# A change to a kernel

A Trainium2 kernel in raw Bass. Each change is traced through the code before it is run; then its result is given, and at the end why.

## The inputs

From the reference program:

~~~python
D_MODEL = 1024
BATCH = 1
SEQ = 512
DEPTH = 1
D_MIX = D_MODEL
ATT_WIDTH = D_MIX // 2
POOL_WIDTH = D_MIX - ATT_WIDTH
HEAD_DIM = 64
N_HEADS = ATT_WIDTH // HEAD_DIM
IDX_HEADS = 4
IDX_DIM = 64
IDX_ROPE_DIM = 32
INDEX_TOPK = 256
POOL_WINDOWS = (2, 4, 8, 16)
N_POOL_GROUPS = len(POOL_WINDOWS)
POOL_CH = POOL_WIDTH // N_POOL_GROUPS
D_FF = 2816
ROPE_THETA = 10000.0
NORM_EPS = 1e-6
Q_BLOCK = 128
IN_SPLITS = (ATT_WIDTH, ATT_WIDTH, ATT_WIDTH, IDX_HEADS * IDX_DIM, IDX_DIM, IDX_HEADS, POOL_WIDTH)
IN_COLS = sum(IN_SPLITS)
GRID_W = 64
CTX_LEN = 256
A_HEADS = 8
A_KV_HEADS = 2
A_GROUPS = A_HEADS // A_KV_HEADS
B_HEADS = 8
B_KV_HEADS = 2
B_GROUPS = B_HEADS // B_KV_HEADS
WINDOW = 128
BLOCK = 128
CONV_WIDTH = 3
LN_EPS = 1e-5
QK_EPS = 1e-6
N_MOD = 6
DEEPNORM_ALPHA = (2.0 * DEPTH) ** 0.25
DEEPNORM_BETA = (8.0 * DEPTH) ** -0.25
OFF_QA = 0
OFF_KA = OFF_QA + A_HEADS * HEAD_DIM
OFF_VA = OFF_KA + A_KV_HEADS * HEAD_DIM
OFF_QB = OFF_VA + A_KV_HEADS * HEAD_DIM
def setup_inputs(seed=0):
    out = dict(first_inputs(seed))
    for name, value in second_inputs(seed + 1).items():
        if name != "x":
            out[name + "_2"] = value
    return out
def setup_inputs(seed=0):
    import zlib
    import numpy as np
    out = dict(_drawn_inputs(seed))
    spreads = {}
    factors = {'ffn1_norm': 4.541,
     'mix_norm': 3.858,
     'q_norm': 8.0,
     'k_norm': 8.0,
     'ffn2_norm': 7.579,
     'ctx_2': 8.0,
     'c_ctx_2': 4.854,
     'b_mod_2': 6.121,
     'b_in_2': 8.0,
     'attn_sink_2': 8.0,
     'q_norm_g_2': 8.0,
     'k_norm_g_2': 8.0,
     'w_branch_a_2': 2.715,
     'w_branch_b_2': 3.194,
     'ln1_b_2': 2.873,
     'conv_b_2': 8.0,
     'ln2_b_2': 2.851}
    for name, (base, spread) in spreads.items():
        noise = np.random.default_rng([zlib.crc32(name.encode()), seed]).standard_normal(out[name].shape)
        drawn = base * np.exp(spread * noise) if base else spread * noise
        out[name] = jnp.asarray(drawn.astype(out[name].dtype))
    for name, factor in factors.items():
        out[name] = (out[name] * factor).astype(out[name].dtype)
    return out
~~~

## The kernel

This version passes the check below. Parts that the changes do not touch are left out, as marked.

~~~python
from contextlib import ExitStack
import numpy as np
import concourse.bass as bass
from concourse import mybir
F32 = mybir.dt.float32
F32R = mybir.dt.float32r
I32 = mybir.dt.int32
ALU = mybir.AluOpType
ACT = mybir.ActivationFunctionType
AX_X = mybir.AxisListType.X
P = 128
D = 1024
S = 512
KT = D // P
ST = S // P
# ... lines 16 to 20 left out
DH = 64
NH = 8
ATT = NH * DH
# ... lines 24 to 39 left out
SLOTS = 4
SLAB = 8 * P
# ... lines 42 to 62 left out
    before = np.where(col >= row, np.float32(0), neg)
    after = np.where(col <= row, np.float32(0), neg)
# ... lines 65 to 70 left out
        for where, half in parts:
# ... lines 72 to 84 left out
        self.engine, self.sem, self.n, self.links = engine, sem, 0, 0
# ... lines 86 to 111 left out
def _build(nc, t, stack):
    stages = []
    def stage(name, slabs, width, sources):
        base = sum(s["slabs"] for s in stages)
        dmas = len(sources(0, 0))
        raw = sum(s["slabs"] // SLOTS * s["dmas"] for s in stages)
        stages.append(dict(name=name, slabs=slabs, width=width, sources=sources, base=base,
                           dmas=dmas, raw=raw, its=slabs // SLOTS))
# ... lines 120 to 152 left out
    stage_of = {s["name"]: s for s in stages}
# ... lines 154 to 177 left out
    actH = at("actH", ("act", 0), KT * S, F32R)
    actL = at("actL", ("act", KT * S), KT * S, F32R)
    hidH = at("hidH", ("hid", 0), KT * S, F32R)
    hidL = at("hidL", ("hid", KT * S), KT * S, F32R)
    raw = sb("raw", SLOTS * SLAB)
    wH = sb("wH", SLOTS * SLAB, F32R)
    region("low", SLOTS * SLAB)
    wL = at("wL", ("low", 0), SLOTS * SLAB, F32R)
# ... lines 186 to 190 left out
    gain0 = sb("gain0", KT)
# ... lines 192 to 224 left out
    ident = cv("ident")
# ... lines 226 to 232 left out
    xnat = at("xnat", ("hid", 0), ST * D)
    vec_rows = at("vec_rows", ("hid", ST * D), 4 * P)
# ... lines 235 to 238 left out
    ctx_nat = at("ctx_nat", ("kv", 0), CT * D)
# ... lines 240 to 252 left out
    k1 = at("k1", ("hid", KT * S), ST * ATT)
# ... lines 254 to 277 left out
    dev = at("dev", ("free", 10 * S), 2 * S)
    ln2_gB = at("ln2_gB", ("kv", 0), D)
    ln2_bB = at("ln2_bB", ("kv", D), D)
    out_nat = at("out_nat", ("free", 8 * S), ST * D)
    aff = at("aff", ("free", 8 * S), 2 * HS)
    ps = stack.enter_context(nc.psum_tensor("ps", [P, 8, 512], F32))
# ... lines 284 to 289 stand in the diff
    v_late = sem("v_late")
    raw_in = [sem(f"raw_in{j}") for j in range(SLOTS)]
    mod_in = [sem(f"mod_in{q}") for q in range(2)]
    cleared = sem("cleared")
    hi_ready = sem("hi_ready")
    lo_ready = sem("lo_ready")
    slab_done = sem("slab_done")
    drained_v, drained_a = sem("drained_v"), sem("drained_a")
    v_step, a_step, p_step = sem("v_step"), sem("a_step"), sem("p_step")
    vec_T, cols_ready = sem("vec_T"), sem("cols_ready")
    gain_in, gain_T, gain_ready = sem("gain_in"), sem("gain_T"), sem("gain_ready")
    xT = sem("xT")
    act_hi = sem("act_hi")
    act_ready = sem("act_ready")
# ... lines 304 to 381 left out
    TURNED_FOR = {0: 6, NH: 8, 2 * NH: 10, 3 * NH: 12, 4 * NH: len(TURNS2)}
    ACC_TOTAL = [KT, 2 * KT, 3 * KT, 5 * KT, 6 * KT]
    MOD_FIRST = {("f1", 2): 4, ("f2", 0): 7, ("f2", 1): 11}
    CTX_SUMS = {("f1_down0", 1, 0): 0, ("f1_up1", 0, 0): 1, ("f1_up1", 2, 0): 2, ("f1_down1", 0, 1): 3}
    ACT_BEFORE = {"f1": 0, "f2": 2 * KT, "f3": 5 * KT}
    SILU_BEFORE = {f"f{a}_up{n}": NF * (a - 1) + f0 for a in (1, 2) for n, (f0, _) in enumerate(PARTS)}
# ... lines 388 to 393 stand in the diff
    TILE_TURN = {NH * q - 4: q for q in range(1, ST)}
    POOL_AT = {1: 0, 3: 1, 8: 2, 12: 3}
    POOL_BANK = (5, 7, 5, 5)
    PICK_AT = range(2, 22, 2)
    EARLY_TURN = {27: 0, 28: 1, 29: 2, 30: 3}
    AT1_BANK = (5, 6, 3, 1)
# ... lines 400 to 411 left out
    def tile(buf, n, w=S):
        return buf[:, bass.ds(n * w, w)]
    def bank(b, w=512, first=0):
        return ps[:, b, first:first + w]
# ... lines 416 to 418 left out
        src = ps[own, TURN_BANK[n], :].rearrange("p (m s) -> p m s", m=2 if what == "c" else 4)
# ... lines 420 to 427 left out
        src = ps[own, TURN_BANK[n], :]
# ... lines 429 to 433 left out
    def out_block(n):
        return out_nat[:, (n % ST) * D + (n // ST) * 512:][:, 0:512]
    block = stack.enter_context(nc.Block())
    def rotate(E, link, v, tmp, heads, groups, half, cos, sin, last=None):
# ... lines 438 to 459 left out
        return src[:, q * ATT:(q + 1) * ATT].rearrange("p (h d) -> p h d", h=NH)
    def rotated(E, link, src, n, q, tmp):
        rotate(E, link, heads(src, q), tmp[:].rearrange("p (h d) -> p h d", h=NH), NH, 1, DH // 2,
               gained(n, 0, q), gained(n, 1, q))
    def times_scale(E, src, scales, q):
        return E.tensor_tensor(heads(src, q), heads(src, q),
# ... lines 466 to 475 stand in the diff
            for c, src in st["sources"](i, j):
                k, n = src.shape[1], src.shape[2]
                dst = raw[:, j * SLAB + c * P:j * SLAB + c * P + k * n].rearrange("p (k n) -> p k n", k=k)
                sp.dma_start(dst, src).then_inc(raw_in[j], 16)
        def slabs(st, first, end):
            def body(i):
                for j in range(SLOTS):
                    slab(st, i, j)
            loop(sp, first, end, body)
# ... lines 485 to 491 stand in the diff
                for name, src in vec_sources[1:]:
                    g, first, n = VEC[name]
                    sp.dma_start(vec_rows[first:first + n, g * P:(g + 1) * P],
                                 src.rearrange("(r c) -> r c", c=P)).then_inc(vec_in, 16)
            if st["name"] == "q":
                sp.wait_ge(mod_cols, 7)
                sp.wait_ge(slab_done, stage_of["idx"]["base"])
                sp.dma_start(pool_w[:].rearrange("c (g d) -> c g d", g=4),
                             t["pool_w"][0].rearrange("g c d -> c g d")).then_inc(misc_in, 16)
            if st["name"] == "f2_up2":
                sp.wait_ge(mod_cols, 12)
                sp.dma_start(bias2[:], t["b_in_2"][0:1, 0:1536].broadcast_to([P, 1536])).then_inc(bias_in, 16)
            if st["name"] == "f3_up1":
                sp.wait_ge(slab_done, stage_of["f3_up0"]["base"])
                sp.dma_start(ln2_gB[:], t["ln2_g_2"].broadcast_to([P, D])).then_inc(gb_in, 16)
                sp.dma_start(ln2_bB[:], t["ln2_b_2"].broadcast_to([P, D])).then_inc(gb_in, 16)
            slabs(st, begun, st["its"])
        for n in range(2 * ST):
            q, half = n // 2, n % 2
            sp.wait_ge(fin_v, n + 1)
            sp.dma_start(t["out"][0, q * P:(q + 1) * P, half * 512:(half + 1) * 512],
                         out_nat[:, q * D + half * 512:q * D + half * 512 + 512]).then_inc(stored, 16)
        sp.wait_ge(stored, 16 * 2 * ST)
    @block.gpsimd
    def _(pool):
        nc.gpsimd.memset(vec_rows[:], 0.0).then_inc(cleared, 1)
        nc.gpsimd.memset(ones[:], 1.0 / D).then_inc(cleared, 1)
# ... lines 519 to 522 left out
        def lows(st, i, then=None, slots=range(SLOTS)):
            for j in slots:
                a, w = j * SLAB, st["width"]
                for n, b in enumerate((a, a + w // 2)):
                    pool.wait_ge(hi_ready, i * 8 + ((st["base"] + j) * 2 + n + 1))
                    nc.gpsimd.tensor_tensor(wL[:, b:b + w // 2], raw[:, b:b + w // 2], wH[:, b:b + w // 2].bitcast(F32),
                                            ALU.subtract).then_inc(lo_ready, 1)
                if then:
                    then(j)
# ... lines 532 to 534 left out
        def pooling(g):
# ... lines 536 to 549 left out
            link(G.tensor_tensor(head, head, u[:, 0:w - 1], ALU.subtract))
            link(G.tensor_tensor(src, src, inv_w[:, g:g + 1].broadcast_to([P, S]), ALU.mult))
            link(G.tensor_tensor(u, src, u, ALU.subtract))
            G.tensor_copy(u[:, 0:w - 1], head).then_inc(pooled, 1)
            pool.wait_ge(pooled, g + 1)
        def key_turned(q):
            pool.wait_ge(qk_sq, q + 1)
            rotated(G, link, k1, 1, q, sq)
        def key_scaled(q):
            pool.wait_ge(k_scaled, 1)
            times_scale(G, k1, k_scale, q).then_inc(k_rot, 1)
        def zero_halves(buf, w, done):
            heads = buf[:].rearrange("p (a b s) -> p a b s", b=2, s=w)
            G.memset(heads[upper, :, 0, :], 0.0).then_inc(done, 1)
            G.memset(heads[lower, :, 1, :], 0.0).then_inc(done, 1)
            pool.wait_ge(done, 2)
        def normal_low(n):
            half, k = n // KT, n % KT
            pool.wait_ge(shifted, n + 1)
            pool.wait_ge(act_hi, 4 * KT + n + 1)
            G.tensor_tensor(half_of(actL, k, half), aff[:, (n % 2) * HS:][:, 0:HS], half_of(actH, k, half).bitcast(F32),
                            ALU.subtract).then_inc(act_low, 1)
        for st in stages:
# ... lines 573 to 587 left out
            else:
                if st["name"] == "merge":
                    pool.wait_ge(q2_rot, 1)
                    pool.wait_ge(lo_ready, (st["base"]) * 2)
# ... lines 592 to 594 left out
                if st["name"] == "idx":
                    pool.wait_ge(slab_done, stage_of["ctxkv"]["base"])
                    pool.wait_ge(lo_ready, st["base"] * 2)
                    zero_halves(qiT, S, qi_zero)
                if st["name"] == "pool":
                    pool.wait_ge(slab_done, stage_of["idx"]["base"])
                    pool.wait_ge(lo_ready, st["base"] * 2)
# ... lines 602 to 615 left out
    def _(pe):
        def product(out, a, b, first, last):
            return nc.tensor.matmul(out, a, b, start=first, stop=last)
        def split_product(out, wh, wl, xh, xl, first, last):
            product(out, wh, xh, first, False)
            product(out, wh, xl, False, False)
            return product(out, wl, xh, False, last)
# ... lines 623 to 627 left out
        def spread_rows(n, b=5):
            pe.wait_ge(rn_ready, n + 1)
            for q in range(ST):
                mm = product(bank(b, P, q * P), rn[:, q:q + 1].broadcast_to([P, P]), ident, True, True)
            mm.then_inc(row_bcast, 1)
        def feature_tiles(name, opH, opL, ready, K=KT, drained=drained_v, after=None, late=None, peel=0, during=None, tail=None,
                          first=None, paired=False):
            st = stage_of[name]
            def body(i, js=range(SLOTS)):
                for j in js:
                    pe.wait_ge(lo_ready, (i * 4 + (st["base"] + j + 1)) * 2)
                    pe.wait_ge(drained, i * 4 + (drain_base[name] + j - 3))
                    for k in range(K):
# ... lines 641 to 643 left out
                        mm = split_product(bank(j), wH[:, a:a + P], wL[:, a:a + P],
# ... lines 645 to 649 left out
                    mm.then_inc(slab_done, 1)
# ... lines 651 to 656 left out
            for i in range(peel):
                if i == 0 and first:
                    first()
                elif i == 0 and paired:
                    slab_pair(name, ready, K, after=after)
                    body(0, range(2, SLOTS))
# ... lines 663 to 667 left out
        def slab_pair(name, ready, K, after=None):
            st, d0 = stage_of[name], drain_base[name]
            for ks in (range(K - 1), (K - 1,)):
                for j in range(2):
                    for k in ks:
                        if k == 0:
                            pe.wait_ge(lo_ready, (st["base"] + j + 1) * 2)
# ... lines 675 to 678 left out
                        mm = split_product(bank(j), wH[:, a:a + P], wL[:, a:a + P],
                                           hidH[:, k * S:(k + 1) * S], hidL[:, k * S:(k + 1) * S], k == 0, k == K - 1)
                        if k == K - 1:
                            mm.then_inc(slab_done, 1)
                            if after:
                                after(0, j)
        def token_tiles(name, width, bank0, before, after=None, tiles=None, inside=None):
            st = stage_of[name]
            before()
            for j in range(SLOTS):
                pe.wait_ge(lo_ready, (st["base"] + j + 1) * 2)
                if tiles is not None:
                    pe.wait_ge(act_ready, tiles + 2 * j + 2)
                for kk in range(2):
                    k, a = 2 * j + kk, j * SLAB + kk * width
                    for q in range(ST):
                        xh, xl = (b[:, k * S + q * P:k * S + (q + 1) * P] for b in (actH, actL))
                        o = bank(bank0 + q, width)
                        product(o, xh, wH[:, a:a + width], k == 0, False)
                        product(o, xl, wH[:, a:a + width], False, False)
                        mm = product(o, xh, wL[:, a:a + width], False, k == KT - 1)
                    if inside and kk == 0:
                        inside(j)
                mm.then_inc(slab_done, 1)
                if after:
                    after(j)
        def vector_turns():
            pe.wait_ge(vec_in, VEC_DMAS * 16)
            pe.wait_ge(gain_ready, 1)
# ... lines 708 to 740 stand in the diff
                mm = nc.tensor.transpose(bank(4 + q, P, k * P), x[:, (4 * half + k) * S + q * P:][:, 0:P], ident)
            if 3 in ks:
                mm.then_inc(fin_T, 1)
        def token_halves(name, ready, K, seen, early, hook):
            st, d0 = stage_of[name], drain_base[name]
            slab_pair(name, ready, K)
            for j in range(2, SLOTS):
                pe.wait_ge(lo_ready, (st["base"] + j + 1) * 2)
                pe.wait_ge(drained_v, d0 + j - 3)
                for k in range(K):
                    a = j * SLAB + k * P
                    mm = split_product(bank(j), wH[:, a:a + P], wL[:, a:a + P],
                                       hidH[:, k * S:(k + 1) * S], hidL[:, k * S:(k + 1) * S], k == 0, k == K - 1)
                    early(j, k)
                mm.then_inc(slab_done, 1)
            for half in range(2):
                for j in range(SLOTS):
                    if half == 0:
                        pe.wait_ge(lo_ready, (st["base"] + 4 + j + 1) * 2)
# ... lines 760 to 762 left out
                    for k in range(K):
                        a = j * SLAB + k * P
                        mm = split_product(bank(j, HS, half * HS), wH[:, a:a + P], wL[:, a:a + P],
                                           half_of(hidH, k, half), half_of(hidL, k, half), k == 0, k == K - 1)
                        if k == K - 1:
                            mm.then_inc(slab_done if half else half_done, 1)
# ... lines 769 to 790 left out
        def third_slabs():
            st, d0 = stage_of["f3_up0"], drain_base["f3_up0"]
            for half in range(2):
                for js in ((0, 1, 2), (3,)):
                    for k in range(KT):
                        for j in js:
                            if half == 0 and k == 0:
                                pe.wait_ge(lo_ready, (st["base"] + j + 1) * 2)
                                pe.wait_ge(drained_v, d0 + j - 3)
                            n = half * KT + k
                            if j == js[0] and js[0] == 0 and n < DVE_LOWS:
                                pe.wait_ge(act_ready, 5 * KT + n + 1)
# ... lines 803 to 805 left out
                            mm = split_product(bank(j, HS, half * HS), wH[:, a:a + P], wL[:, a:a + P],
                                               half_of(actH, k, half), half_of(actL, k, half), k == 0, k == KT - 1)
                            if half == 1 and k == KT - 1:
                                mm.then_inc(slab_done, 1)
# ... lines 810 to 872 left out
        for j in range(SLOTS):
            pe.wait_ge(lo_ready, (st["base"] + j + 1) * 2)
            for kk in range(4):
# ... lines 876 to 878 left out
                for q in range(CT):
# ... lines 880 to 882 left out
                    xh, xl = (c[k // 4][:, at_k + q * P:at_k + (q + 1) * P] for c in (hcH, hcL))
# ... lines 884 to 886 left out
            mm.then_inc(slab_done, 1)
            if j == 1:
                row_sums(1)
        def before_idx():
            pe.wait_ge(act_ready, 2 * KT)
# ... lines 892 to 914 left out
        for j in range(SLOTS):
            pe.wait_ge(lo_ready, (st["base"] + j + 1) * 2)
            pe.wait_ge(drained_v, drain_base["ctxkv"] + j + 1)
            for k in range(KT):
# ... lines 919 to 921 left out
                if k == KT - 1:
                    mm.then_inc(slab_done, 1)
# ... lines 924 to 1048 left out
        def first_out1():
            base = stage_of["out1"]["base"]
            pe.wait_ge(logit, len(group1))
            pe.wait_ge(lo_ready, (base + 1) * 2)
# ... lines 1053 to 1056 left out
            pe.wait_ge(lo_ready, (base + 3) * 2)
            out1_part(2, range(4, KT))
            out1_part(0, range(4)).then_inc(slab_done, 1)
            pe.wait_ge(lo_ready, (base + 2) * 2)
            out1_part(1, range(4, KT))
            out1_part(1, range(4)).then_inc(slab_done, 1)
            out1_part(2, range(4)).then_inc(slab_done, 1)
            pe.wait_ge(lo_ready, (base + 4) * 2)
            out1_part(3, range(4, KT))
            out1_part(3, range(4)).then_inc(slab_done, 1)
# ... lines 1067 to 1113 left out
        feature_tiles("gates", actH, actL, (act_ready, 3 * KT), drained=drained_a, tail=first_turns)
        attention(group2, len(group1), probT2, during2)
        pe.wait_ge(logit, len(group1) + len(group2))
        for k in range(KT):
# ... lines 1118 to 1120 left out
            for q in range(ST):
                mm = nc.tensor.transpose(bank(k, P, q * P), src[:, q * ATT + (k % 4) * P:][:, 0:P], ident)
            mm.then_inc(at_T, 1)
        def merge(i):
            for j in range(SLOTS):
                pe.wait_ge(lo_ready, (i * 4 + (stage_of["merge"]["base"] + j + 1)) * 2)
                pe.wait_ge(drained_v, i * 4 + (drain_base["merge"] + j - 3))
                for k in range(KT):
                    if j == 0:
                        pe.wait_ge(act_ready, 4 * KT + k + 1)
                    a = j * SLAB + k * P
                    mm = split_product(bank(j + 4 * (k // 4)), wH[:, a:a + P], wL[:, a:a + P],
                                       actH[:, k * S:(k + 1) * S], actL[:, k * S:(k + 1) * S], k % 4 == 0, k % 4 == 3)
                mm.then_inc(slab_done, 1)
        loop(pe, 0, 2, merge)
        def provisional_mean(j, k):
# ... lines 1137 to 1140 left out
            product(bank(4), ones[:], acc[:], True, True)
            for q in range(ST):
                mm = product(ps[:, 5, 8 + q:9 + q], acc[:, q * P:(q + 1) * P], ones[:, 0:1], True, True)
            mm.then_inc(mean_sum, 1)
        def moments(half):
            pe.wait_ge(acc_done, ACC_TOTAL[2] + 4 * (half + 2))
            pe.wait_ge(sq_added, 4 * (half + 2))
            for q in (2 * half, 2 * half + 1):
                product(ps[:, 5, q:q + 1], acc[:, q * P:(q + 1) * P], ones[:, 0:1], True, True)
                mm = product(ps[:, 5, 4 + q:5 + q], sq[:, q * P:(q + 1) * P], ones[:, 0:1], True, True)
            mm.then_inc(row_sum, 1)
        def spread_moments(half):
            pe.wait_ge(rn_ready, 4 + half)
            for q in (2 * half, 2 * half + 1):
                product(bank(6, P, q * P), rn[:, q:q + 1].broadcast_to([P, P]), ident, True, True)
                mm = product(bank(7, P, q * P), ln_mean[:, q:q + 1].broadcast_to([P, P]), ident, True, True)
# ... lines 1157 to 1162 left out
    def _(act):
        chain = Chain(act, a_step)
        link = chain.link
        act.dma_start(ident, t["const"][:, 0:P]).then_inc(const_in, 16)
        act.wait_ge(cleared, 1)
        act.dma_start(vec_rows[0:KT, 0:P], vec_sources[0][1].rearrange("(r c) -> r c", c=P)).then_inc(gain_in, 16)
# ... lines 1169 to 1175 left out
        def split(st, i, j):
            if st is None:
                return
            a, w = j * SLAB, st["width"]
            act.wait_ge(raw_in[j], i * (16 * st["dmas"]) + 16 * (st["raw"] + st["dmas"]))
            if st["name"] != "f1_up0" or not isinstance(i, int):
                act.wait_ge(slab_done, i * 4 + (st["base"] + j - 3))
            for b in (a, a + w // 2):
                nc.scalar.activation(wH[:, b:b + w // 2], raw[:, b:b + w // 2], ACT.Copy).then_inc(hi_ready, 1)
        def slabs(name, per, drain, finish=None, unroll=False, last=None):
            st = stage_of[name]
            def body(i, then, k):
                for j in range(SLOTS):
                    drain(i, j)
                    split(then, k, j)
# ... lines 1191 to 1195 left out
            else:
                chain.loop(0, st["its"] - 1, per, lambda i: body(i, st, i + 1))
            links = chain.links
            if last:
                last(st["its"] - 1)
            else:
# ... lines 1202 to 1214 stand in the diff
                act.wait_ge(sq_ready, n - 1)
            nc.scalar.activation((sq, rB)[n % 2][:], xnat[:, q * D + half * 512:][:, 0:512], ACT.Square,
                                 accum_out=ssq[:, n:n + 1]).then_inc(sq_ready, 1)
        act.dma_start(const[:, P:], t["const"][:, P:]).then_inc(tables_in, 16)
        for dst, src in ((gain1[:, 0:DH], t["q_norm"]), (gain1[:, DH:], t["k_norm"]),
                         (gain2[:, 0:DH], t["q_norm_g_2"]), (gain2[:, DH:], t["k_norm_g_2"]),
# ... lines 1221 to 1234 left out
        def silu(name):
            def drain(i, j):
# ... lines 1237 to 1239 left out
                else:
                    f = i * 2 + j // 2
                    act.wait_ge(h_ready, f + (SILU_BEFORE[name] + 1))
                    nc.scalar.activation(tile(hidH, f), h[:], ACT.Copy).then_inc(h_high, 1)
            return drain
        def normed(name, gain, acc0):
            def drain(i, j):
                m = i * 4 + j
                act.wait_ge(drained_v, i * 4 + (drain_base[name] + j + 1))
                nc.scalar.activation(tile(actH, m), tile(x, m), ACT.Copy, scale=col(gain, m)).then_inc(act_hi, 1)
# ... lines 1250 to 1266 left out
        def token_stage(name, bank0, into, width, wait=None, first=None, order=range(ST)):
            st = stage_of[name]
            for j in range(SLOTS - 1):
                split(nxt[name], 0, j)
            if first:
                first()
            act.wait_ge(slab_done, st["base"] + SLOTS)
# ... lines 1274 to 1276 left out
            for q in order:
                nc.scalar.activation(into[:, q * width:(q + 1) * width], bank(bank0 + q, width), ACT.Copy,
                                     scale=rn[:, q:q + 1]).then_inc(drained_a, ST // len(order))
            if not first:
                split(nxt[name], 0, SLOTS - 1)
# ... lines 1282 to 1298 left out
        for j in range(SLOTS):
            if j == 3:
                relus(4, 12)
            act.wait_ge(slab_done, stage_of["pool"]["base"] + j + 1)
            nc.scalar.activation(tile(u_pool, j), bank(j), ACT.Copy).then_inc(drained_a, 1)
            split(stage_of["k"], 0, j)
            if j == 1:
                act.wait_ge(idx_T, 1)
                for half in (lower, upper):
                    nc.scalar.activation(kiT[half, :], ps[0:DH, 6, :], ACT.Copy).then_inc(idx_keys, 1)
                relus(0, 4)
        token_stage("k", 4, k1, ATT, wait=(idx_rel_used, 12))
# ... lines 1311 to 1313 left out
        def tile_columns(q):
# ... lines 1315 to 1317 left out
            for b, half in enumerate((lower, upper)):
                nc.scalar.activation(into[half, :, b, :], src[half], ACT.Copy).then_inc(qk_out, 1)
            act.wait_ge(qk_T, 2 * q + 2)
            nc.scalar.activation(kT1[:].rearrange("p (a s) -> p a s", a=4)[:, :, q * P:(q + 1) * P],
                                 bank(3).rearrange("p (a s) -> p a s", a=4), ACT.Copy).then_inc(qk_out, 1)
        def pool_high(g):
            act.wait_ge(pool_mm, g + 1)
            nc.scalar.activation(tile(hidH, 4 + g), bank(POOL_BANK[g]), ACT.Copy,
                                 scale=col("pool_scale", g)).then_inc(pool_hi, 1)
# ... lines 1327 to 1345 left out
        def attention(units, n0, probT, during, begun):
            def copy(n):
# ... lines 1348 to 1351 left out
                nc.scalar.activation(probT[:, (n % 2) * 768:][:, 0:w], bank(4, w), ACT.Copy).then_inc(probT_a, 1)
# ... lines 1353 to 1367 left out
        for k in range(4):
            act.wait_ge(at_T, k + 1)
            nc.scalar.activation(tile(hidH, k), bank(AT1_BANK[k]), ACT.Copy).then_inc(at_hi, 1)
        load_mod(7)
        slabs("out1", 0, normed("out1", "ffn2_norm", ACC_TOTAL[1]))
        def modulated(i, j):
            m = i * 4 + j
            act.wait_ge(drained_v, i * 4 + (drain_base["f2_down2"] + j + 1))
            nc.scalar.activation(tile(actH, m), tile(x, m), ACT.Identity, scale=modc[:, bass.ds(m + 8, 1)],
                                 bias=modc[:, bass.ds(m, 1)]).then_inc(act_hi, 1)
# ... lines 1378 to 1382 left out
        def gate(i, j):
            act.wait_ge(slab_done, i * 4 + (stage_of["gates"]["base"] + j + 1))
            nc.scalar.activation(tile(gates, i * 4 + j), bank(j), ACT.Sigmoid,
                                 bias=col("b_gate", i * 4 + j)).then_inc(drained_a, 1)
        def turned_high(n):
            act.wait_ge(q2_T, max(n, 1) + 1)
            src, high, _, copy = turned(n)
            nc.scalar.activation(high, src, ACT.Copy).then_inc(q2_hi, 1)
            if copy is not None:
                nc.scalar.activation(copy, src, ACT.Copy).then_inc(k2_hi, 1)
# ... lines 1393 to 1404 left out
        def during2(n):
            u = n - len(group1)
            if u == 0:
                act.wait_ge(slab_done, stage_of["merge"]["base"])
# ... lines 1409 to 1415 left out
        for k in range(KT):
            act.wait_ge(at_T, 4 + k + 1)
            nc.scalar.activation(tile(actH, k), bank(k), ACT.Copy).then_inc(at_hi, 1)
# ... lines 1419 to 1426 left out
        def affine(n):
            half, k = n // KT, n % KT
            act.wait_ge(normed_x, n + 1)
            if 2 <= n < DVE_LOWS + 2:
                act.wait_ge(act_ready, 5 * KT + n - 1)
            elif n >= 2:
                act.wait_ge(act_low, n - 1 - DVE_LOWS)
            for into, done in ((aff[:, (n % 2) * HS:][:, 0:HS], shifted), (half_of(actH, k, half), act_hi)):
                nc.scalar.activation(into, half_of(x, k, half), ACT.Identity, scale=ln_col[:, k:k + 1],
                                     bias=ln_col[:, KT + k:KT + k + 1]).then_inc(done, 1)
# ... lines 1437 to 1458 left out
        def conv(name, n0):
            def drain(i, j):
                chan = i * 2 + (PARTS3[n0][0] + j // 2 + (NF if j % 2 else 0))
                buf = (cg, cu)[j % 2][:, (j // 2) * S:(j // 2 + 1) * S]
                act.wait_ge(slab_done, i * 4 + (stage_of[name]["base"] + j + 1))
                act.wait_ge(hid_ready, i * 2 + (2 * (NF + KT) + PARTS3[n0][0] + j // 2 - 1))
                nc.scalar.activation(buf, bank(j), ACT.Identity, scale=col("conv_w1", chan),
# ... lines 1466 to 1474 left out
        def copied(n):
            act.wait_ge(fin_T, n + 1)
            nc.scalar.activation(out_block(n), bank(4 + n % ST), ACT.Copy,
                                 accum_out=ssq[:, (0, 20)[n // ST] + n % ST:][:, 0:1]).then_inc(fin_sum, 1)
        def squared(n):
# ... lines 1480 to 1482 left out
            nc.scalar.activation(tile(sq2, n % 2), bank(4 + q) if n >= ST else out_block(n), ACT.Square, scale=D ** -0.5,
# ... lines 1484 to 1506 left out
    def _(dve):
        chain = Chain(dve, v_step)
        link = chain.link
        V = nc.vector
# ... lines 1511 to 1529 left out
        def rows_spread(n, b=5):
            dve.wait_ge(row_bcast, n + 1)
            V.tensor_copy(rB[:], bank(b)).then_inc(stat_out, 1)
            dve.wait_ge(stat_out, n + 1)
        def spread_scale(n):
            row_root(n)
            rows_spread(n)
# ... lines 1537 to 1550 stand in the diff
        dve.wait_ge(sq_ready, KT)
        V.tensor_tensor(small[:, 0:ST], ssq[:, 0:ST], ssq[:, ST:2 * ST], ALU.add).then_inc(acc_done, KT)
        dve.wait_ge(acc_done, KT)
        link(V.tensor_scalar(small[:, 0:ST], small[:, 0:ST], 1.0 / D, RMS_EPS, ALU.mult, ALU.add))
        spread_scale(0)
        def mod_products(chunk, half, ctx_too):
# ... lines 1557 to 1578 left out
        def hidden(name, i, q, hid0):
            st, d0 = stage_of[name], drain_base[name]
            f = i * 2 + q
            dve.wait_ge(slab_done, i * 4 + (st["base"] + 2 * q + 1))
            V.tensor_tensor(g1[:], bank(2 * q), rB[:], ALU.mult).then_inc(drained_v, 1)
            dve.wait_ge(slab_done, i * 4 + (st["base"] + 2 * q + 2))
# ... lines 1585 to 1589 left out
            V.tensor_tensor(tile(hidL, f), h[:], tile(hidH, f).bitcast(F32), ALU.subtract).then_inc(hid_ready, 1)
            dve.wait_ge(hid_ready, f + (hid0 + 1))
        def add_down(name):
            st, d0 = stage_of[name], drain_base[name]
            def body(i, hook=None):
                for j in range(SLOTS):
# ... lines 1596 to 1598 left out
                    dve.wait_ge(slab_done, i * 4 + (st["base"] + j + 1))
# ... lines 1600 to 1615 left out
        def last_down(name, scale, gain, act0, hi0, sq0, acc0):
            st, d0 = stage_of[name], drain_base[name]
            link(V.memset(acc[:], 0.0))
            def body(i):
                for j in range(SLOTS):
                    m = i * 4 + j
                    dve.wait_ge(slab_done, i * 4 + (st["base"] + j + 1))
                    V.scalar_tensor_tensor(tile(x, m), bank(j), scale, tile(x, m), ALU.mult, ALU.add).then_inc(drained_v, 1)
                    dve.wait_ge(drained_v, i * 4 + (d0 + j + 1))
                    dve.wait_ge(act_hi, i * 4 + (hi0 + j + 1))
                    V.scalar_tensor_tensor(tile(actL, m), tile(x, m), col(gain, m), tile(actH, m).bitcast(F32),
                                           ALU.mult, ALU.subtract).then_inc(act_ready, 1)
# ... lines 1628 to 1630 left out
            dve.wait_ge(act_ready, act0 + KT)
        def context_operand():
            dve.wait_ge(ctx_T, 1)
            for k in range(KT):
# ... lines 1635 to 1639 left out
                V.tensor_tensor(lo, h[:, (k % 2) * CTX:][:, 0:CTX], hi.bitcast(F32), ALU.subtract).then_inc(hc_ready, 1)
# ... lines 1641 to 1678 left out
        for g, v in ((0, vA), (1, vB)):
            dve.wait_ge(slab_done, stage_of["ctxkv"]["base"] + 2 * g + 2)
# ... lines 1681 to 1766 left out
        def pool_low(g):
            dve.wait_ge(pool_hi, g + 1)
            V.scalar_tensor_tensor(tile(hidL, 4 + g), bank(POOL_BANK[g]), col("pool_scale", g),
                                   tile(hidH, 4 + g).bitcast(F32), ALU.mult, ALU.subtract).then_inc(hid_ready, 1)
# ... lines 1771 to 1775 left out
        def rest_of_v(n):
            if n == 1:
                pick(3, 5, 6)
            if n == 2:
                dve.wait_ge(slab_done, stage_of["v"]["base"] + SLOTS)
                for q in (1, 3):
                    V.tensor_scalar(tile(v1, q), bank(4 + q), rn[:, q:q + 1], None, ALU.mult).then_inc(v_late, 1)
        def attention(units, n0, probT, during=None):
            def logits(n):
# ... lines 1785 to 1791 left out
                V.tensor_tensor_reduce(out=prob_of(n)[:, 0:u["W"]], in0=src, in1=u["mask"],
                                       scale=-(DH ** -0.5), scalar=start, op0=ALU.add, op1=ALU.min,
# ... lines 1794 to 1837 left out
        for k in range(4):
            dve.wait_ge(at_hi, k + 1)
            V.tensor_tensor(tile(hidL, k), bank(AT1_BANK[k]), tile(hidH, k).bitcast(F32), ALU.subtract).then_inc(hid_ready, 1)
# ... lines 1841 to 1859 left out
        st, d0 = stage_of["f2_down2"], drain_base["f2_down2"]
        def modulated(i):
            for j in range(SLOTS):
                m = i * 4 + j
                dve.wait_ge(slab_done, i * 4 + (st["base"] + j + 1))
# ... lines 1865 to 1868 left out
                dve.wait_ge(act_hi, i * 4 + (3 * KT + j + 1))
                V.tensor_tensor(tile(actL, m), h[:], tile(actH, m).bitcast(F32), ALU.subtract).then_inc(act_ready, 1)
                dve.wait_ge(act_ready, i * 4 + (3 * KT + j + 1))
# ... lines 1872 to 1876 left out
        for g in range(3):
            dve.wait_ge(slab_done, stage_of[f"proj{g}"]["base"] + SLOTS)
# ... lines 1879 to 1904 left out
        def turned_low(n):
# ... lines 1906 to 1909 left out
            V.tensor_tensor(low, src, high.bitcast(F32), ALU.subtract).then_inc(q2_lo, 1)
# ... lines 1911 to 1916 left out
        for k in range(KT):
            dve.wait_ge(at_hi, 4 + k + 1)
            V.tensor_tensor(tile(actL, k), bank(k), tile(actH, k).bitcast(F32), ALU.subtract).then_inc(act_ready, 1)
        dve.wait_ge(late_gate, 1)
        def merge(i):
            for j in range(SLOTS):
                m = i * 4 + j
                dve.wait_ge(slab_done, i * 4 + (stage_of["merge"]["base"] + j + 1))
# ... lines 1925 to 1929 left out
                V.tensor_tensor(tile(hidL, m), mA[:], tile(hidH, m).bitcast(F32), ALU.subtract).then_inc(hid_ready, 1)
                dve.wait_ge(hid_ready, i * 4 + (2 * NF + KT + j + 1))
        chain.loop(0, 2, 12, merge)
        def gated_tile(name, i, j, gate0):
            m = i * 4 + j
            dve.wait_ge(slab_done, i * 4 + (stage_of[name]["base"] + j + 1))
            V.scalar_tensor_tensor(tile(x, m), bank(j), modc[:, bass.ds(m + gate0, 1)], tile(x, m),
                                   ALU.mult, ALU.add).then_inc(drained_v, 1)
        def half_tile(name, half, j, gate0, seen):
            m = 4 + j
            xh = half_of(x, m, half)
            if half:
                dve.wait_ge(slab_done, stage_of[name]["base"] + m + 1)
# ... lines 1943 to 1958 left out
        def centre(e):
# ... lines 1960 to 1962 left out
            V.tensor_tensor(part(dev, e), x[:, k * S + first:][:, 0:w], rB[:, first:first + w],
                            ALU.subtract).then_inc(centred, 1)
# ... lines 1965 to 1994 left out
        def normal(n):
            half, k = n // KT, n % KT
            xh = half_of(x, k, half)
            link(V.tensor_tensor(xh, xh, bank(7, HS, half * HS), ALU.subtract))
            V.tensor_tensor(xh, xh, bank(6, HS, half * HS), ALU.mult).then_inc(normed_x, 1)
        def low(n):
            half, k = n // KT, n % KT
            dve.wait_ge(shifted, n + 1)
            dve.wait_ge(act_hi, 4 * KT + n + 1)
            V.tensor_tensor(half_of(actL, k, half), aff[:, (n % 2) * HS:][:, 0:HS], half_of(actH, k, half).bitcast(F32),
                            ALU.subtract).then_inc(act_ready, 1)
# ... lines 2006 to 2062 left out
        def conv(i, n):
            name, (f0, nf) = f"f3_up{n}", PARTS3[n]
            s, d = stage_of[name], drain_base[name]
# ... lines 2066 to 2097 left out
        def turned_sum(q):
            V.tensor_tensor_reduce(out=out_block(ST + q), in0=bank(4 + q), in1=zero[:, 0:1].broadcast_to([P, S]),
                                   scale=1.0, scalar=0.0, op0=ALU.add, op1=ALU.add,
# ... lines 2101 to 2170 left out
        for half in range(2):
# ... lines 2172 to 2192 left out
~~~

## The check

Each version is built for the chip and then run in the instruction-level simulator with its race detector on. The run must end, and the outputs must be finite and agree with the reference within bounds. A version can fail by a data race, a semaphore race, a deadlock, NaN or inf, wrong values, a read of memory that it has not written, or a refusal by the build. The simulator fills memory that was never written with NaN and refuses most reads of bytes that still belong to an earlier tile.

## Change 1, to the kernel above

~~~diff
--- before.py
+++ after.py
@@ -284,6 +284,7 @@
     def sem(name):
         return stack.enter_context(nc.semaphore(name))
     x_in = [sem(f"x_in{n}") for n in range(2 * ST)]
+    first_in = sem("first_in")
     vec_in, const_in, misc_in, ctx_in, bias_in = sem("vec_in"), sem("const_in"), sem("misc_in"), sem("ctx_in"), sem("bias_in")
     tables_in = sem("tables_in")
     late_gate = sem("late_gate")
@@ -388,6 +389,7 @@
     SQUARED = [(k, 0, S) for k in range(4)] + [(k, half * HS, HS) for half in range(2) for k in range(4, KT)]
     MISC_DMAS = 7
     DVE_LOWS = 4
+    X_BANK = (4, 5, 6, 7, 2, 3, 1, 4)
     blocks_of = [u["W"] // P for u in group1 + group2]
     BY_ACT = blocks_of[:len(group1)] + [max(1, nb // 2) for nb in blocks_of[len(group1):]]
     V_TURNS = [sum(nb > a for nb, a in zip(blocks_of[:n], BY_ACT)) for n in range(len(blocks_of) + 1)]
@@ -466,10 +468,14 @@
                                scales[:, q * NH:][:, 0:NH].unsqueeze(2).broadcast_to([P, NH, DH]), ALU.mult)
     @block.sync
     def _(sp):
+        def first_half_slab(half, done):
+            src = stages[0]["sources"](0, 0)[0][1][:, 4 * half:4 * half + 4, :]
+            sp.dma_start(raw[:, half * 512:half * 512 + 512].rearrange("p (k n) -> p k n", k=4), src).then_inc(done, 16)
         for half in range(2):
             for q in range(ST):
                 sp.dma_start(xnat[:, q * D + half * 512:][:, 0:512],
                              t["x"][0, q * P:(q + 1) * P, half * 512:(half + 1) * 512]).then_inc(x_in[half * ST + q], 16)
+            first_half_slab(half, (first_in, raw_in[0])[half])
         def slab(st, i, j, first=False):
             if not first:
                 sp.wait_ge(lo_ready, (i * 4 + (st["base"] + j - 3)) * 2)
@@ -485,7 +491,7 @@
         for st in stages:
             begun = 0
             if st["name"] == "f1_up0":
-                for j in range(SLOTS):
+                for j in range(1, SLOTS):
                     slab(st, 0, j, first=True)
                 begun = 1
                 sp.wait_ge(cleared, 1)
@@ -708,33 +714,59 @@
             for g in range(4):
                 mm = nc.tensor.transpose(bank(7, P, g * P), vec_rows[:, g * P:(g + 1) * P], ident)
             mm.then_inc(vec_T, 1)
+        def x_block(k, q):
+            return nc.tensor.transpose(bank(X_BANK[k], P, q * P), xnat[:, q * D + k * P:q * D + (k + 1) * P], ident)
         pe.wait_ge(const_in, 16)
-        for k in range(KT):
-            if k >= 4:
-                pe.wait_ge(act_ready, k - 3)
+        pe.wait_ge(gain_in, 16)
+        nc.tensor.transpose(bank(1, KT), vec_rows[0:KT, 0:P], ident[0:KT, 0:KT]).then_inc(gain_T, 1)
+        for q in range(ST - 1):
+            pe.wait_ge(x_in[q], 16)
+            for k in range(4):
+                x_block(k, q)
+        pe.wait_ge(x_in[ST - 1], 16)
+        for k in range(4):
+            x_block(k, ST - 1).then_inc(xT, 1)
+        def second_x_half():
             for q in range(ST):
-                if k % 4 == 0:
-                    pe.wait_ge(x_in[k // 4 * ST + q], 16)
-                mm = nc.tensor.transpose(bank(2 + k % 4, P, q * P), xnat[:, q * D + k * P:q * D + (k + 1) * P], ident)
-            mm.then_inc(xT, 1)
-            if k == 0:
-                pe.wait_ge(gain_in, 16)
-                nc.tensor.transpose(bank(7, KT), vec_rows[0:KT, 0:P], ident[0:KT, 0:KT]).then_inc(gain_T, 1)
+                pe.wait_ge(x_in[ST + q], 16)
+            pe.wait_ge(gain_ready, 1)
+            for k in range(4, KT):
+                if k == KT - 1:
+                    pe.wait_ge(act_ready, 1)
+                    pe.wait_ge(drained_v, 1)
+                for q in range(ST):
+                    mm = x_block(k, q)
+                mm.then_inc(xT, 1)
         def first_slabs():
-            for j, k0, k1, then in ((0, 0, 4, None), (1, 0, 4, vector_turns), (0, 4, 8, None), (1, 4, 8, None),
-                                    (2, 0, 8, lambda: spread_rows(0)), (3, 0, 8, None)):
-                if k0 == 0:
-                    pe.wait_ge(lo_ready, (j + 1) * 2)
-                for k in range(k0, k1):
-                    if j == 0:
-                        pe.wait_ge(act_ready, k + 1)
+            pe.wait_ge(hi_ready, 1)
+            for k in range(4):
+                a, xh, xl = k * P, tile(actH, k), tile(actL, k)
+                pe.wait_ge(act_hi, k + 1)
+                product(bank(0), wH[:, a:a + P], xh, k == 0, False)
+                pe.wait_ge(act_ready, k + 1)
+                product(bank(0), wH[:, a:a + P], xl, False, False)
+            second_x_half()
+            pe.wait_ge(lo_ready, 1)
+            for k in range(4):
+                product(bank(0), wL[:, k * P:(k + 1) * P], tile(actH, k), False, False)
+            pe.wait_ge(lo_ready, 2)
+            for k in range(4, KT):
+                pe.wait_ge(act_ready, k + 1)
+                mm = split_product(bank(0), wH[:, k * P:(k + 1) * P], wL[:, k * P:(k + 1) * P],
+                                   tile(actH, k), tile(actL, k), False, k == KT - 1)
+            mm.then_inc(slab_done, 1)
+            pe.wait_ge(drained_v, KT)
+            for j in range(1, SLOTS):
+                pe.wait_ge(lo_ready, (j + 1) * 2)
+                for k in range(KT):
                     a = j * SLAB + k * P
                     mm = split_product(bank(j), wH[:, a:a + P], wL[:, a:a + P],
-                                       actH[:, k * S:(k + 1) * S], actL[:, k * S:(k + 1) * S], k == 0, k == KT - 1)
-                if k1 == KT:
-                    mm.then_inc(slab_done, 1)
-                if then:
-                    then()
+                                       tile(actH, k), tile(actL, k), k == 0, k == KT - 1)
+                    if (j, k) == (1, 3):
+                        vector_turns()
+                mm.then_inc(slab_done, 1)
+                if j == 2:
+                    spread_rows(0)
         def natural(n, ks=range(4)):
             half, q = n // ST, n % ST
             for k in ks:
@@ -1202,13 +1234,21 @@
                 body(st["its"] - 1, nxt.get(name), 0)
             assert chain.links - links == per
         act.wait_ge(gain_T, 1)
-        nc.scalar.activation(gain0[:], bank(7, KT), ACT.Copy).then_inc(gain_ready, 1)
+        nc.scalar.activation(gain0[:], bank(1, KT), ACT.Copy).then_inc(gain_ready, 1)
         act.wait_ge(gain_ready, 1)
+        def half_of_first_slab(half, landed):
+            act.wait_ge(landed, 16)
+            nc.scalar.activation(wH[:, half * 512:half * 512 + 512], raw[:, half * 512:half * 512 + 512],
+                                 ACT.Copy).then_inc(hi_ready, 1)
         for k in range(KT):
-            act.wait_ge(drained_v, k + 1)
-            nc.scalar.activation(tile(actH, k), tile(x, k), ACT.Copy, scale=gain0[:, k:k + 1]).then_inc(act_hi, 1)
-            if k in (1, 2, 4, 5):
-                split(stage_of["f1_up0"], 0, (1, 2, 4, 5).index(k))
+            act.wait_ge(xT, k + 1)
+            nc.scalar.activation(tile(actH, k), bank(X_BANK[k]), ACT.Copy, scale=gain0[:, k:k + 1]).then_inc(act_hi, 1)
+            if k == 2:
+                half_of_first_slab(0, first_in)
+            if k == 3:
+                half_of_first_slab(1, raw_in[0])
+            if k in (5, 6, 7):
+                split(stage_of["f1_up0"], 0, k - 4)
         for n in range(2 * ST):
             half, q = n // ST, n % ST
             if n >= 2:
@@ -1537,14 +1577,21 @@
         def add_term(term, count):
             V.tensor_tensor(acc[:], acc[:], term, ALU.add).then_inc(acc_done, 1)
             dve.wait_ge(acc_done, count)
-        for k in range(KT + 1):
-            if k < KT:
-                dve.wait_ge(xT, k + 1)
-                V.tensor_copy(tile(x, k), bank(2 + k % 4)).then_inc(drained_v, 1)
-            if k:
-                dve.wait_ge(act_hi, k)
-                V.scalar_tensor_tensor(tile(actL, k - 1), bank(2 + (k - 1) % 4), gain0[:, k - 1:k],
-                                       tile(actH, k - 1).bitcast(F32), ALU.mult, ALU.subtract).then_inc(act_ready, 1)
+        def x_copy(k):
+            dve.wait_ge(xT, k + 1)
+            V.tensor_copy(tile(x, k), bank(X_BANK[k])).then_inc(drained_v, 1)
+        def x_low(k):
+            dve.wait_ge(act_hi, k + 1)
+            V.scalar_tensor_tensor(tile(actL, k), bank(X_BANK[k]), gain0[:, k:k + 1], tile(actH, k).bitcast(F32),
+                                   ALU.mult, ALU.subtract).then_inc(act_ready, 1)
+        x_copy(0)
+        for k in range(4):
+            x_low(k)
+        for k in range(1, 4):
+            x_copy(k)
+        for k in range(4, KT):
+            x_low(k)
+            x_copy(k)
         dve.wait_ge(vec_T, 1)
         V.tensor_copy(cols[:], bank(7)).then_inc(cols_ready, 1)
         dve.wait_ge(cols_ready, 1)
~~~

### Trace

1. The diff, hunk by hunk.
   - A new semaphore `first_in`.
   - `X_BANK = (4, 5, 6, 7, 2, 3, 1, 4)`, the PSUM bank of each transposed x tile.
   - SP: slab 0 arrives as two half DMAs, `raw[:, 0:512]` on `first_in` and `raw[:, 512:1024]` on `raw_in[0]`.
   - SP: the first slab loop starts at j = 1.
   - PE: the gain transpose moves to bank 1, x transposes use `X_BANK`, and `first_slabs` is rewritten around bank 0.
   - ACT: gain read from bank 1; actH comes from PSUM after `xT`; slab 0 is converted in halves; slabs 1 to 3 at k = 5, 6, 7.
   - DVE: `x_copy` and `x_low` reordered, on `X_BANK`.

2. Does the half-slab load fill the same bytes and counts? `first_half_slab` takes `src[:, 4 * half:4 * half + 4, :]` into a 512-column destination with k=4, so n = 128. A source with k = 8 and n = 128 fills SLAB = 1024 alone, which makes `dmas` 1. The source lines are left out, but these shapes agree. `raw_in[0]` gains 16 from the second half, which is what later waits `16 * (st["raw"] + st["dmas"])` assume. `first_in` gets 16 once and is waited on once. The count closes.

3. Is `hi_ready` still numbered as GpSimd expects? `lows` waits for `(0 + 0) * 2 + n + 1`, which is 1 and 2 for slab 0. ACT issues half 0 after k = 2 (value 1), half 1 after k = 3 (value 2), then two for each of slabs 1, 2, 3 (up to 8). GpSimd reads raw half 0 only after ACT waited on its DMA. SP's reuse of slot 0 still waits on `lo_ready`. No gap there.

4. Who orders the gain path? PE waits for `const_in` and `gain_in`, transposes `vec_rows[0:KT, 0:P]` into bank 1 and increments `gain_T`. ACT copies bank 1 into gain0, increments `gain_ready` and waits on it before using gain0 as a scale. DVE reads gain0 in `x_low(0)` after `act_hi` 1, which follows that wait. PE overwrites bank 1 in `x_block(6, q)` only after `pe.wait_ge(gain_ready, 1)`. Closed.

5. First x half on PE. For q = 0, 1, 2 the loop writes 128 columns each of banks 4 to 7; q = 3 finishes each bank and increments `xT` to 1, 2, 3, 4. The Trainium skill's tensor engine page says matmuls complete in program order, so `xT` 1 covers all four blocks of bank 4. Later PE writes are to other banks, so a reader of bank 4 meets no PE write.

6. Bank reuse in the second half. Tiles 4, 5, 6 go to banks 2, 3, 1, fresh apart from the gain. Tile 7 goes to bank 4, whose readers are ACT's activation 0, `x_copy(0)` and `x_low(0)`. PE waits `act_ready` 1, which is `x_low(0)` and itself follows `act_hi` 1, and `drained_v` 1, which is `x_copy(0)`. All three readers are behind it.

7. Can the new order stall? PE in `first_slabs` needs `hi_ready` 1, which ACT gives after k = 2 from `xT` 3; that is already issued. `act_hi` 4 needs `xT` 4. `act_ready` 1 to 4 needs DVE past `x_copy(0)` and the `x_low` calls, all on `xT` at most 4. PE then runs `second_x_half` and raises `xT` to 8. ACT k = 3 then waits for `raw_in[0]`, a DMA with no compute dependence. ACT k = 4 to 7 and DVE's `x_low(4)` to `x_copy(7)` follow. PE reaches `lo_ready` 1 and 2, which depend on ACT's two halves alone, then `act_ready` 5 to 8, then `drained_v` 8. `vector_turns` comes at (1, 3) and `spread_rows(0)` after j = 2, while DVE's waits on `vec_T` and `row_bcast` come after its x loop. No cycle appears.

8. Accumulation in bank 0. The first product has `start` at k = 0; every other has False until k = 7 carries `stop`. The terms are wH·xh and wH·xl for k = 0 to 3, wL·xh for 0 to 3, and all three for 4 to 7: 24 products, the full split sum. Transposes in between touch banks 1 to 4, so their clearing of written bits stays outside bank 0. wH for k = 4 to 7 is covered by `lo_ready` 2, since GpSimd waited for `hi_ready` 2.

9. Later banks. `pe.wait_ge(drained_v, KT)` stands before j = 1. `x_copy(7)` is the eighth and last DVE instruction of the loop, so x tiles in banks 1 to 7 are all read. ACT's reads precede `x_copy(7)`, because each `x_low` waited on `act_hi`. Hence bank 1 for slab 1, bank 7 for `vector_turns` and bank 5 for `spread_rows(0)` are free.

10. Did dropping ACT's `drained_v` wait expose xnat or x? The squares read xnat after ACT saw `xT` 8; PE waited on every `x_in` before that, so the data has landed. x is now written by DVE alone, and later users follow `slab_done`, behind PE's wait for `drained_v` 8. Nothing reads x early.

11. Do ACT and DVE meet on one bank? For k = 1 to 3, `x_copy(k)` follows `x_low(3)`, which waited for `act_hi` 4. For k = 4 to 7, `x_low(k)` waits for `act_hi` k + 1 before either DVE read. For k = 0, `x_copy(0)` waits only for `xT` 1, and so does ACT's `activation(tile(actH, 0), bank(X_BANK[0]), ...)`. Both read bank 4, all partitions, with nothing between them. Previously ACT read `tile(x, k)` in SBUF, so this pair is new.

12. What does that pair do? The Trainium skill's PSUM page counts ScalarE-read with VectorE-read of one bank and quadrant as a collision on silicon, with wrong data. The check is a simulator with a race detector. Two reads change no bytes, so neither order alters a value; only a detector that counts read against read as a bank conflict would object. Among the printed lines, ACT's `squared` takes `bank(4 + q) if n >= ST` and DVE's `turned_sum` reads `bank(4 + q)`, with the waits of the former left out; that hints at such pairs in the passing version but does not settle it.

13. Operand checks. DVE's `x_low` has one PSUM tensor input and one SBUF tensor input; ACT reads PSUM and writes SBUF; the DMAs write SBUF. All are legal.

14. Weighing. Counts, bank reuse, accumulation and progress all close. The riskiest new access is PE's second use of bank 4, closed by `pe.wait_ge(act_ready, 1)` and `pe.wait_ge(drained_v, 1)`. The remaining doubt is the unordered pair of reads of bank 4 at k = 0, which would fail as B if reads alone count. The forecast is a pass, with that as the main alternative.

Verdict before the run: it passes the check (chance of passing: 66 in 100).

### Result

The version failed with a data race.

~~~text
PsumBankConflict: PSUM bank conflict (core 0): Activation READ(ps) and the earlier DVE READ(ps) both use PSUM bank 4, partitions 0-31, and nothing orders them: the earlier instruction is DVE instruction #1 and engine Activation is only synchronized with DVE instructions through #0.
Prior Instruction I-13909 : DVE TensorCopy wait:S[xT]>=1 out=[dt.float32@x_set:[[4096, 128], [1, 512]]] in=[dt.float32@ps_set+2048:[[4096, 128], [1, 512]]]  update:S[drained_v]++1
Current Instruction I-11162 : ACT Activation wait:S[xT]>=1 out=[dt.float32r@actH_49_set:[[4096, 128], [1, 512]]] in=[dt.float32@ps_set+2048:[[4096, 128], [1, 512]], 0, dt.float32@gain0_set:[[8, 128], [1, 1]], 0] func=ActivationFunctionType.Copy  update:S[act_hi]++1
~~~

## Trying a fix

Step 11 found this pair: the Activation read is `activation(tile(actH, 0), ...)` and DVE instruction #1 is `x_copy(0)`, both waiting for `xT` 1 on bank 4. DVE must read after `act_hi` 1; placing `x_copy(0)` behind `x_low(0)` supplies that order.

~~~diff
--- before.py
+++ after.py
@@ -1585,8 +1585,7 @@
             V.scalar_tensor_tensor(tile(actL, k), bank(X_BANK[k]), gain0[:, k:k + 1], tile(actH, k).bitcast(F32),
                                    ALU.mult, ALU.subtract).then_inc(act_ready, 1)
-        x_copy(0)
         for k in range(4):
             x_low(k)
-        for k in range(1, 4):
+        for k in range(4):
             x_copy(k)
         for k in range(4, KT):
~~~

Every `x_copy(k)` now follows an `x_low(k)` that waited for `act_hi` k + 1, so no x bank is read by both engines unordered. `drained_v` still reaches 8, and its first count still means `x_copy(0)`. That count now needs `act_hi` 4, hence `xT` 4, which PE issues before `second_x_half`, so no cycle arises. The remaining risk is a second conflict hidden behind this one, perhaps in left-out lines. Chance of passing: 87 in 100.

The patched version passed the check.

The run confirms that ordering the two reads of bank 4 ends the conflict; it was not made on a chip. The patch cures the fault but adds more order than needed: `x_copy(0)` now stands behind `x_low(3)`, so it gives up the early copy, though `x_low(0)` alone would do. The try's "DVE must read after `act_hi` 1" is too strong: ACT waiting for `drained_v` 1 before its k = 0 read would also order them.

## Why change 1 failed

The rule that decides is the Trainium skill's PSUM page's: no two of TensorE, ScalarE and VectorE may use one bank and quadrant at once, reads against reads included. Before the change ACT waited for `drained_v` k + 1 and read `tile(x, k)` in SBUF.

On a chip. The PSUM page measured ScalarE-read against VectorE-read in one bank and quadrant as raising `PSUM_COLLISION`, with colliding readers mostly getting wrong data, so harm is likely.

The trace in hindsight. Step 11 had the exact pair. Step 12 went wrong: it cited the PSUM page's rule, then let "Two reads change no bytes" discount it, assuming without checking that the detector might ignore reads. The hint from `squared` and `turned_sum` was no evidence, as the step half admitted.

Step 14 ranked PE's second use of bank 4 as the riskiest access, although `act_ready` 1 and `drained_v` 1 close it. Step 5's "Later PE writes are to other banks" is false for tile 7, which step 6 places in bank 4 behind those waits.

Step 10's "behind PE's wait for `drained_v` 8" is false for `slab_done` 1, which PE raises before that wait; only the counts from 2 on stand behind it. Step 9 holds: `x_copy(7)` is the last instruction of the DVE loop over k = 4 to 7 and the eighth to raise `drained_v`, and each `x_low(k)` waited for `act_hi` k + 1. The 24-product count of step 8 is right.

To carry over. When a change moves one engine's read from an SBUF copy to the PSUM bank itself, check that a wait orders it against every other engine's read of that bank and quadrant, not only against writes. ScalarE and VectorE reads of one bank and quadrant count as a conflict by the PSUM page and by this message.
